# A change to a kernel

A Trainium2 kernel in Tile for eight cores. Each change is traced through the code before it is run; then its result is given, and at the end why.

## The inputs

From the reference program:

~~~python
D_MODEL = 2048
BATCH = 1
SEQ = 1024
DEPTH = 1
PLE_DIM = 256
ATTN_WIDTH = D_MODEL // 2
POOL_WIDTH = D_MODEL - ATTN_WIDTH
HEAD_DIM = 64
N_HEADS = ATTN_WIDTH // HEAD_DIM
N_KV_HEADS = max(1, N_HEADS // 8)
KV_GROUP = N_HEADS // N_KV_HEADS
WINDOW = 128
BLOCK = WINDOW
POOL_WINDOWS = (2, 4, 8, 16)
N_POOL_GROUPS = len(POOL_WINDOWS)
POOL_GROUP_DIM = POOL_WIDTH // N_POOL_GROUPS
REL_BUCKETS = 32
REL_MAX_DIST = 128
LN_EPS = 1e-5
DEEPNORM_ALPHA = (2.0 * DEPTH) ** 0.25
DEEPNORM_BETA = (8.0 * DEPTH) ** -0.25
Q_COLS = N_HEADS * HEAD_DIM
KV_COLS = N_KV_HEADS * HEAD_DIM
SPLIT_SIZES = (Q_COLS, KV_COLS, KV_COLS, ATTN_WIDTH, POOL_WIDTH, POOL_WIDTH)
SPLIT_POINTS = tuple(int(c) for c in np.cumsum(SPLIT_SIZES)[:-1])
IN_COLS = int(sum(SPLIT_SIZES))
kernel_name = "hymba_swa_sink_pool_deepnorm"
_drawn_inputs = setup_float32
def setup_float32(seed: int = 0) -> dict:
    key = jax.random.key(0)
    ks = jax.random.split(key, 14)
    f32 = jnp.float32
    x = jax.random.normal(ks[0], (BATCH, SEQ, D_MODEL), f32)
    p = jax.random.normal(ks[1], (DEPTH, BATCH, SEQ, PLE_DIM), f32)
    w_in = jax.random.normal(ks[2], (DEPTH, D_MODEL, IN_COLS), f32) * D_MODEL ** -0.5
    b_in = jax.random.normal(ks[3], (DEPTH, IN_COLS), f32) * 0.02
    w_out = jax.random.normal(ks[4], (DEPTH, D_MODEL, D_MODEL), f32) * (D_MODEL ** -0.5 * DEEPNORM_BETA)
    attn_sinks = jax.random.normal(ks[5], (DEPTH, N_HEADS), f32) * 0.5
    rel_bias = jax.random.normal(ks[6], (REL_BUCKETS, N_HEADS), f32) * 0.1
    w_pool = jax.random.normal(ks[7], (DEPTH, N_POOL_GROUPS, POOL_GROUP_DIM, POOL_GROUP_DIM), f32) * POOL_GROUP_DIM ** -0.5
    pool_scale = 1.0 + 0.1 * jax.random.normal(ks[8], (DEPTH, POOL_WIDTH), f32)
    w_ple = jax.random.normal(ks[9], (DEPTH, PLE_DIM, D_MODEL), f32) * PLE_DIM ** -0.5
    w_gate_ple = jax.random.normal(ks[10], (DEPTH, D_MODEL, D_MODEL), f32) * D_MODEL ** -0.5
    ln_gain = 1.0 + 0.02 * jax.random.normal(ks[11], (DEPTH, D_MODEL), f32)
    ln_bias = 0.02 * jax.random.normal(ks[12], (DEPTH, D_MODEL), f32)
    return {"x": x, "p": p, "w_in": w_in, "b_in": b_in, "w_out": w_out,
            "attn_sinks": attn_sinks, "rel_bias": rel_bias, "w_pool": w_pool,
            "pool_scale": pool_scale, "w_ple": w_ple, "w_gate_ple": w_gate_ple,
            "ln_gain": ln_gain, "ln_bias": ln_bias}
def setup_float32(seed=0):
    import zlib
    import numpy as np
    out = dict(_drawn_inputs(seed))
    spreads = {}
    factors = {'b_in': 8.0,
     'attn_sinks': 61.315,
     'rel_bias': 26.333,
     'pool_scale': 3.58,
     'ln_gain': 8.44,
     'ln_bias': 8.442}
    for name, (base, spread) in spreads.items():
        noise = np.random.default_rng([zlib.crc32(name.encode()), seed]).standard_normal(out[name].shape)
        drawn = base * np.exp(spread * noise) if base else spread * noise
        out[name] = __import__('jax').numpy.asarray(drawn.astype(out[name].dtype))
    for name, factor in factors.items():
        out[name] = (out[name] * factor).astype(out[name].dtype)
    return out
def setup_inputs():
    return {k: jnp.asarray(v).astype(jnp.bfloat16) for k, v in setup_float32(0).items()}
~~~

## The kernel

This version passes the check below.

~~~python
import numpy as np
import ml_dtypes
import concourse.bass as bass
import concourse.mybir as mybir
from concourse.libnrt import (
    PhysicalAddress,
    get_dma_mask_from_physical,
    logical_to_physical_core_id,
)
from concourse.kernels.custom_comms.operand import DstId, remote_transfer
BF = mybir.dt.bfloat16
F32 = mybir.dt.float32
ACT = mybir.ActivationFunctionType
ALU = mybir.AluOpType
AX = mybir.AxisListType
ALPHA = float(2.0**0.25)
NEG = -1e30
COL4 = ("core_b", "hbm")
OQ, OKV, OG, OU, OP = 0, 1024, 1280, 2304, 3328
C_A, C_A0, C_AP, C_AH, C_PEN, C_M, C_W = 0, 128, 256, 272, 288, 290, 418
def input_shard_spec():
    return {
        "x": (None, "core_a", None),
        "p": (None, None, "core_a", None),
        "w_out": (None, None, COL4),
        "w_gate_ple": (None, None, COL4),
        "w_ple": (None, None, COL4),
        "ln_gain": (None, COL4),
        "ln_bias": (None, COL4),
        "attn_sinks": (None, COL4),
        "rel_bias": (None, COL4),
        "w_pool": (None, COL4, None, None),
        "pool_scale": (None, COL4),
    }
def _constants():
    tab = np.zeros((8, 128, C_W), np.float32)
    t = np.arange(128)
    for pid in range(8):
        r, c = divmod(pid, 4)
        w = 2 ** (c + 1)
        lag = t[None, :] - t[:, None]
        inside = (lag >= 0) & (lag < w)
        eye = np.eye(128)
        main = inside / w - eye
        first = inside / np.minimum(t + 1, w)[None, :] - eye
        lagp = lag + 128
        prev = ((lagp >= 0) & (lagp < w)) / w
        tab[pid, :, C_A : C_A + 128] = main
        tab[pid, :, C_A0 : C_A0 + 128] = first if r == 0 else main
        tab[pid, :, C_AP : C_AP + 16] = prev[:, :16]
        tab[pid, :, C_AH : C_AH + 16] = prev[:, :16] * (r == 1)
        tab[pid, :, C_PEN] = NEG if r == 0 else 0.0
        tab[pid, :, C_M : C_M + 128] = lag >= 0
    return tab.astype(ml_dtypes.bfloat16)
def _onehot():
    d = np.arange(384) - 127
    ok = (d >= 0) & (d < 128)
    df = np.maximum(d, 1).astype(np.float32)
    large = 16 + (np.log(df / np.float32(16)) / np.float32(np.log(8.0)) * np.float32(16)).astype(np.int32)
    b = np.where(d < 16, np.maximum(d, 0), np.minimum(large, 31))
    oh = np.zeros((33, 384), np.float32)
    oh[np.where(ok, b, 32), np.arange(384)] = 1.0
    return oh.astype(ml_dtypes.bfloat16)
def _routes(arm, targets, most=16):
    src = int(arm) % 128
    first = arm.logical - arm.logical % 8
    free, per, res = 0xFFFF, min(most, 16 // len(targets)), []
    for t in targets:
        phys = logical_to_physical_core_id(first + t, arm.node_id_4, trn_type="TRN2")
        ok = get_dma_mask_from_physical(src, phys) & free
        mask = sum(1 << e for e in [e for e in range(16) if ok >> e & 1][:per])
        free &= ~mask
        pa = PhysicalAddress.from_phys(phys)
        res.append((t, DstId(rid=pa.rid, pnc=pa.pnc), mask))
    return res
def kernel(tc, ins, outs):
    nc = tc.nc
    out = outs[0]
    PE, V, S, G, SP = nc.tensor, nc.vector, nc.scalar, nc.gpsimd, nc.sync
    pid = nc.partition_id(
        [mybir.EngineType.DVE, mybir.EngineType.Activation, mybir.EngineType.Pool, mybir.EngineType.SP]
    )
    c4 = pid % 4
    r2 = pid // 4
    hk = c4 // 2
    sp_pid = SP.partition_id()
    x, p, w_in, b_in = ins["x"], ins["p"], ins["w_in"], ins["b_in"]
    cst_d = nc.inline_tensor(_constants(), name="core_tables")
    oh_d = nc.inline_tensor(_onehot(), name="bucket_onehot")
    l_d = nc.dram_tensor("hankel_lines", [4, 384], BF)
    with (
        tc.sbuf_pool(name="sb", bufs=1) as sb,
        tc.sbuf_pool(name="wk", bufs=2) as wk,
        tc.psum_pool(name="ps", bufs=1) as ps,
    ):
        def acc(name="acc"):
            return ps.tile([128, 512], F32, name=name, tag="acc", bufs=4)
        def tp(name="tp"):
            return ps.tile([128, 1024], BF, name=name, tag="tp", bufs=2)
        kv_all = sb.tile([128, 9, 256], BF, name="kv_all")
        uh_all = sb.tile([128, 8, 256], BF, name="uh_all")
        bT = sb.tile([128, 8, 512], BF, name="bT")
        aT = [sb.tile([128, 8, 256], BF, name=f"aT{h}") for h in range(2)]
        st_all = [sb.tile([128, 8, 12 if i > 2 else 6], F32, name=f"st_all{i}") for i in range(5)]
        obuf = [sb.tile([128, 2, 4, 512], BF, name=f"obuf{i}") for i in range(3)]
        obuf += [sb.tile([128, 2048], BF, name=f"obuf{i}") for i in (3, 4)]
        o34 = [sb.tile([128, 256], BF, name=f"o{i}") for i in (3, 4)]
        pT2 = sb.tile([128, 8, 128], BF, name="pT2")
        spare = sb.tile([128, 6, 2], BF, name="spare")
        V.memset(spare[:], 0.0)
        shared = [spare[:, 1:6, :], kv_all[:, 1:9, :], uh_all[96:128], bT[:]] + [t[:] for t in aT + st_all + obuf + [pT2]]
        with (
            tc.collective(replica_groups=[list(range(8))], shared_outs=shared, sems=22) as cc,
            tc.manual_schedule(),
        ):
            s_kv, s_uh, s_b, s_a0, s_a1 = cc.sems[:5]
            s_a = [s_a0, s_a1]
            s_st = cc.sems[5:10]
            s_o = [cc.sems[10 + 2 * i : 12 + 2 * i] for i in range(5)]
            s_p = cc.sems[21]
            s_l = cc.sems[20]
            ident_t = sb.tile([128, 128], BF, name="ident")
            ident = ident_t[:]
            V.memset(ident, 1.0)
            G.affine_select(
                out=ident, in_=ident, compare_op=ALU.is_equal, fill=0.0, base=0, pattern=[[-1, 128]], channel_multiplier=1
            )
            wz = sb.tile([128, 512], BF, name="wz", tag="t1")
            V.memset(wz[:], 0.0)
            warm = acc("warm")
            for _ in range(5):
                PE.matmul(warm[:], lhsT=wz[:, 0:128], rhs=wz[:], start=True, stop=True)
            xn = sb.tile([128, 4, 2048], BF, name="xn", tag="big")
            wkv = sb.tile([128, 16, 256], BF, name="wkv", tag="w1")
            wu = sb.tile([128, 16, 256], BF, name="wu", tag="w2")
            wgp = sb.tile([128, 16, 256], BF, name="wgp")
            wq = sb.tile([128, 16, 256], BF, name="wq")
            wg = sb.tile([128, 16, 256], BF, name="wg")
            xv = x[0].rearrange("(i p) d -> p i d", p=128)
            wv = w_in[0].rearrange("(k p) n -> p k n", p=128)
            def ld_w(eng, t, col, k0, k1):
                eng.dma_start(out=t[:, k0:k1, :], in_=wv[:, k0:k1, col])
            def ld_x(a0, a1, eng=SP):
                eng.dma_start(out=xn[:, :, a0:a1], in_=xv[:, :, a0:a1])
            ucol = bass.ds(c4 * 256 + OU, 256)
            ld_x(0, 256)
            ld_x(256, 512, S)
            ld_w(SP, wu, ucol, 0, 4)
            ld_x(512, 768)
            ld_x(768, 1024)
            ld_w(SP, wu, ucol, 4, 8)
            ld_x(1024, 1280)
            ld_x(1280, 1536)
            oh = sb.tile([128, 384], BF, name="oh")
            V.memset(oh[:], 0.0)
            SP.dma_start(out=oh[0:33], in_=oh_d[:, :])
            relb = sb.tile([128, 128], BF, name="relb")
            V.memset(relb[:], 0.0)
            V.memset(relb[32:33, 0:4], NEG)
            SP.dma_start(out=relb[0:32, 0:4], in_=ins["rel_bias"][:, :])
            ld_w(SP, wu, ucol, 8, 12)
            ld_x(1536, 1792)
            ld_x(1792, 2048)
            ld_w(SP, wkv, bass.ds(OKV, 256), 0, 8)
            ld_w(SP, wu, ucol, 12, 16)
            kvb = sb.tile([128, 256], BF, name="kvb")
            SP.dma_start(out=kvb[:], in_=b_in[0:1, OKV : OKV + 256].broadcast_to([128, 256]))
            ld_w(SP, wkv, bass.ds(OKV, 256), 8, 16)
            for k in (0, 8):
                ld_w(SP, wq, bass.ds(c4 * 256 + OQ, 256), k, k + 8)
            cst = sb.tile([128, C_W], BF, name="cst")
            SP.dma_start(out=cst[:], in_=cst_d[bass.ds(pid, 1)].rearrange("o p f -> (o p) f"))
            cols = sb.tile([128, 8], BF, name="cols")
            for n, off in ((0, OQ), (2, OG), (4, OP)):
                SP.dma_start(
                    out=cols[:, n : n + 2],
                    in_=b_in[0, bass.ds(c4 * 256 + off, 256)].rearrange("(j p) -> p j", p=128),
                )
            SP.dma_start(out=cols[:, 6:8], in_=ins["pool_scale"][0].rearrange("(j p) -> p j", p=128))
            sink = sb.tile([128, 4], BF, name="sink")
            SP.dma_start(out=sink[:], in_=ins["attn_sinks"][0:1, :].broadcast_to([128, 4]))
            V.memset(kv_all[:, 0, :], 0.0)
            mhalf = sb.tile([128, 1], F32, name="mhalf")
            V.memset(mhalf[:], -0.5)
            xT = sb.tile([128, 16, 512], BF, name="xT")
            xTo = sb.tile([128, 16, 128], BF, name="xTo", tag="t4")
            up = [acc("up0"), acc("up1")]
            def xpose(g):
                t = tp("xtp")
                for kk in range(2):
                    kd = 2 * g + kk
                    for i in range(4):
                        o = kk * 512 + i * 128
                        PE.transpose(t[:, o : o + 128], xn[:, i, kd * 128 : (kd + 1) * 128], ident)
                dst = xT[:, 2 * g : 2 * g + 2, :]
                src = t[:].rearrange("p (k t) -> p k t", k=2)
                if g % 2 == 0:
                    V.tensor_copy(out=dst, in_=src)
                else:
                    S.copy(out=dst, in_=src)
                G.tensor_copy(out=xTo[:, 2 * g : 2 * g + 2, :], in_=xT[:, 2 * g : 2 * g + 2, bass.ds(c4 * 128, 128)])
            def umm(g):
                for k in (2 * g, 2 * g + 1):
                    for i in range(4):
                        PE.matmul(
                            up[i // 2][:, (i % 2) * 256 : (i % 2) * 256 + 256],
                            lhsT=xT[:, k, i * 128 : (i + 1) * 128],
                            rhs=wu[:, k, :],
                            start=k == 0 and i % 2 == 0,
                            stop=k == 15,
                            skip_group_check=True,
                        )
            for g in range(8):
                xpose(g)
                if g > 0:
                    umm(g - 1)
                if g == 5:
                    lp = acc("lp")
                    PE.matmul(lp[:, 0:384], lhsT=relb[:], rhs=oh[:], start=True, stop=True)
                    ls = sb.tile([4, 384], BF, name="ls")
                    V.tensor_copy(out=ls[:], in_=lp[0:4, 0:384])
                    SP.dma_start(out=l_d[:, :], in_=ls[:])
                    bias = sb.tile([128, 4, 256], BF, name="bias")
                    l_ap = l_d[:, :]
                    SP.dma_start(
                        out=bias[:],
                        in_=bass.AP(tensor=l_ap.tensor, offset=l_ap.offset, ap=[[1, 128], [384, 4], [1, 256]]),
                    )
            kvp = acc("kvp")
            for k in range(16):
                if k == 8:
                    umm(7)
                PE.matmul(kvp[:, 0:256], lhsT=xTo[:, k, :], rhs=wkv[:, k, :], start=k == 0, stop=k == 15)
            kvo = sb.tile([128, 256], BF, name="kvo")
            V.tensor_add(out=kvo[:], in0=kvp[:, 0:256], in1=kvb[:])
            inc = cc.remote_dma_broadcast_einops(
                kv_all[:, 1:9, :], kvo[:], remote_sem=s_kv, repeat="R p f -> S p R f"
            )
            cc.wait_inc(s_kv, inc, acquire=[kv_all[:, 1:9, :]])
            u = sb.tile([128, 4, 256], BF, name="u")
            for h2 in (1, 0):
                S.copy(out=u[:, 2 * h2 : 2 * h2 + 2, :], in_=up[h2][:].rearrange("p (i n) -> p i n", i=2))
            inc = cc.remote_dma_broadcast_einops(
                uh_all[96:128], u[96:128, 3, :], remote_sem=s_uh, repeat="R p f -> S p R f"
            )
            cc.wait_inc(s_uh, inc, acquire=[uh_all[96:128]])
            gain = sb.tile([128, 512], BF, name="gain")
            G.dma_start(out=gain[:], in_=ins["ln_gain"][0:1, :].broadcast_to([128, 512]))
            lnb = sb.tile([128, 512], BF, name="lnb", tag="t1")
            G.dma_start(out=lnb[:], in_=ins["ln_bias"][0:1, :].broadcast_to([128, 512]))
            for k in (0, 8):
                ld_w(SP, wg, bass.ds(c4 * 256 + OG, 256), k, k + 8)
            wpool = sb.tile([128, 2, 256], BF, name="wpool")
            SP.dma_start(out=wpool[:], in_=ins["w_pool"][0, 0].rearrange("(k p) n -> p k n", p=128))
            for k in (0, 8):
                ld_w(SP, wgp, bass.ds(c4 * 256 + OP, 256), k, k + 8)
            wgate = sb.tile([128, 16, 512], BF, name="wgate", tag="big")
            woutb = sb.tile([128, 8, 512], BF, name="woutb", tag="w1")
            wouta = sb.tile([128, 8, 512], BF, name="wouta", tag="w2")
            wple = sb.tile([128, 2, 512], BF, name="wple")
            xr = sb.tile([128, 4, 512], BF, name="xr", tag="t4")
            wgv = ins["w_gate_ple"][0].rearrange("(k p) n -> p k n", p=128)
            wov = ins["w_out"][0].rearrange("(k p) n -> p k n", p=128)
            SP.dma_start(out=wple[:], in_=ins["w_ple"][0].rearrange("(k p) n -> p k n", p=128))
            pn = sb.tile([128, 256], BF, name="pn")
            SP.dma_start(out=pn[:], in_=p[0, 0, bass.ds(c4 * 128, 128), :])
            SP.dma_start(out=xr[:, 0:3], in_=xv[:, 0:3, bass.ds(c4 * 512, 512)])
            for hh in range(2):
                SP.dma_start(
                    out=xr[hh * 64 : hh * 64 + 64, 3, :].rearrange("p (x d) -> p x d", x=2),
                    in_=x[0, 384:512, bass.ds(c4 * 512 + hh * 256, 256)].rearrange("(x r) d -> r x d", x=2),
                )
            for k in (0, 8):
                SP.dma_start(out=wgate[:, k : k + 8, :], in_=wgv[:, k : k + 8, :])
            SP.dma_start(out=woutb[:], in_=wov[:, 8:16, :])
            SP.dma_start(out=wouta[:], in_=wov[:, 0:8, :])
            colf = sb.tile([128, 8], F32, name="colf")
            V.tensor_copy(out=colf[:], in_=cols[:])
            hcol = sb.tile([128, 8], F32, name="hcol")
            V.tensor_scalar_mul(out=hcol[:], in0=cols[:], scalar1=0.5)
            sinkf = sb.tile([128, 4], F32, name="sinkf")
            V.tensor_copy(out=sinkf[:], in_=sink[:])
            def proj(w, j, name):
                a = acc(name)
                for k in range(16):
                    PE.matmul(a[:], lhsT=w[:, k, j * 128 : (j + 1) * 128], rhs=xT[:, k, :], start=k == 0, stop=k == 15)
                return a
            def silu_a(a, n):
                th = wk.tile([128, 512], BF, name="th")
                S.activation(out=th[:], in_=a[:], func=ACT.Tanh, bias=hcol[:, n : n + 1], scale=0.5)
                hb = wk.tile([128, 512], F32, name="hb", tag="f512", bufs=3)
                S.activation(out=hb[:], in_=a[:], func=ACT.Identity, bias=hcol[:, n : n + 1], scale=0.5)
                return th, hb
            def silu_b(th, hb, dst):
                V.scalar_tensor_tensor(out=dst, in0=th[:], scalar=1.0, in1=hb[:], op0=ALU.add, op1=ALU.mult)
            qT = sb.tile([128, 2, 512], BF, name="qT")
            def qproj(j):
                a = proj(wq, j, "q")
                V.tensor_scalar(
                    out=qT[:, j, :], in0=a[:], scalar1=colf[:, j : j + 1], scalar2=0.125, op0=ALU.add, op1=ALU.mult
                )
            ksel = sb.tile([128, 5, 2, 64], BF, name="ksel")
            vsel = sb.tile([128, 5, 64], BF, name="vsel")
            for d in range(2):
                V.tensor_copy(out=ksel[:, :, d, :], in_=kv_all[:, bass.ds(r2 * 4, 5), bass.ds(hk * 64, 64)])
            V.tensor_copy(out=vsel[:], in_=kv_all[:, bass.ds(r2 * 4, 5), bass.ds(hk * 64 + 128, 64)])
            qproj(0)
            kT = sb.tile([128, 640], BF, name="kT")
            t = tp("ktp")
            for j in range(5):
                PE.transpose(t[:, j * 128 : (j + 1) * 128], ksel[:, j].rearrange("p a d -> p (a d)"), ident)
            V.tensor_copy(out=kT[:], in_=t[:, 0:640])
            bias0 = sb.tile([128, 4, 256], BF, name="bias0")
            V.tensor_copy(out=bias0[:, :, 0:128], in_=bias[:, :, 0:128])
            V.tensor_scalar(
                out=bias0[:, :, 128:256],
                in0=bias[:, :, 128:256],
                scalar1=cst[:, C_PEN : C_PEN + 1],
                scalar2=None,
                op0=ALU.add,
            )
            uh = sb.tile([128, 256], BF, name="uh")
            V.memset(uh[:], 0.0)
            V.tensor_copy(out=uh[96:128, :], in_=uh_all[96:128, bass.ds(c4, 1), :].rearrange("p o f -> p (o f)"))
            qproj(1)
            sg = sb.tile([128, 2, 512], BF, name="sg")
            sgp = sb.tile([128, 2, 512], BF, name="sgp")
            ao = [sb.tile([128, 2, 256], BF, name=f"ao{h}") for h in range(2)]
            prs = {}
            pTs = {}
            def scores(i):
                bb = bias0 if i == 0 else bias
                sc = [ps.tile([128, 2, 256], F32, name="sc", tag="sc", bufs=2) for _ in range(2)]
                for h in range(4):
                    lo = (h % 2) * 64
                    PE.matmul(
                        sc[h % 2][:, h // 2, :],
                        lhsT=qT[lo : lo + 64, h // 2, i * 128 : (i + 1) * 128],
                        rhs=kT[lo : lo + 64, i * 128 : i * 128 + 256],
                        start=True,
                        stop=True,
                    )
                ss = wk.tile([128, 4, 256], F32, name="ss")
                mx = wk.tile([128, 4], F32, name="mx")
                nm = wk.tile([128, 4], F32, name="nm")
                for h in range(4):
                    V.tensor_tensor_reduce(
                        out=ss[:, h, :],
                        in0=sc[h % 2][:, h // 2, :],
                        in1=bb[:, h, ::-1],
                        scale=1.0,
                        scalar=sinkf[:, h : h + 1],
                        op0=ALU.add,
                        op1=ALU.max,
                        accum_out=mx[:, h : h + 1],
                    )
                    if h % 2:
                        pair = slice(h - 1, h + 1)
                        V.tensor_scalar_mul(out=nm[:, pair], in0=mx[:, pair], scalar1=-1.0)
                        V.tensor_max(out=ss[:, pair, 0:128], in0=ss[:, pair, 0:128], in1=ss[:, pair, 128:256])
                prs[i] = ss, mx, nm
            def softmax(i):
                ss, mx, nm = prs[i]
                es = wk.tile([128, 4], F32, name="es")
                V.tensor_sub(out=es[:], in0=sinkf[:], in1=mx[:])
                den = wk.tile([128, 4], F32, name="den")
                pr = wk.tile([128, 4, 128], BF, name="pr")
                for h in range(4):
                    S.activation(
                        out=pr[:, h, :], in_=ss[:, h, 0:128], func=ACT.Exp, bias=nm[:, h : h + 1], accum_out=den[:, h : h + 1]
                    )
                S.activation(out=es[:], in_=es[:], func=ACT.Exp)
                prs[i] = (pr, den, es)
            def normal(i):
                pr, den, es = prs[i]
                V.tensor_add(out=den[:], in0=den[:], in1=es[:])
                rd = wk.tile([128, 4], F32, name="rd")
                V.reciprocal(out=rd[:], in_=den[:])
                for h in range(4):
                    V.tensor_scalar(
                        out=pr[:, h, :], in0=pr[:, h, :], scalar1=rd[:, h : h + 1], scalar2=None, op0=ALU.mult
                    )
                prs[i] = pr
            def step(i, w, j, n, dst, before=(), after=()):
                a = proj(w, j, "g")
                for f in before:
                    f()
                scores(i)
                t = silu_a(a, n)
                softmax(i)
                silu_b(*t, dst)
                for f in after:
                    f()
                normal(i)
            def transp(i):
                pc = prs[i]
                t = tp("ptp")
                for h in range(4):
                    PE.transpose(t[:, h * 128 : h * 128 + 128], pc[:, h, :], ident)
                pT = wk.tile([128, 3, 4, 128], BF, name="pT")
                S.copy(out=pT[:, 2], in_=t[:, 0:512].rearrange("p (h q) -> p h q", h=4))
                mask = cst[:, C_M : C_M + 128].rearrange("p (o q) -> p o q", o=1).broadcast_to([128, 4, 128])
                G.tensor_tensor(out=pT[:, 1], in0=pT[:, 2], in1=mask, op=ALU.mult)
                G.tensor_sub(out=pT[:, 0], in0=pT[:, 2], in1=pT[:, 1])
                pTs[i] = pT
            def pv(i):
                pT = pTs[i]
                av = acc("av")
                for h in range(4):
                    lo = (h % 2) * 64
                    for kk in range(2):
                        PE.matmul(
                            av[lo : lo + 64, (h // 2) * 128 : (h // 2) * 128 + 128],
                            lhsT=vsel[:, i + kk, :],
                            rhs=pT[:, kk, h, :],
                            start=kk == 0,
                            stop=kk == 1,
                        )
                V.tensor_tensor(
                    out=ao[i // 2][:, :, (i % 2) * 128 : (i % 2) * 128 + 128],
                    in0=av[:, 0:256].rearrange("p (j q) -> p j q", j=2),
                    in1=sg[:, :, i * 128 : (i + 1) * 128],
                    op=ALU.mult,
                )
            def gather(src, dst, sem):
                for arm in tc.SwitchCoreId([mybir.EngineType.Pool], n=256):
                    rk = arm.logical % 8
                    c = rk % 4
                    cc.remote_dma_fused(
                        [
                            remote_transfer(
                                dst_ids=[d],
                                dma_engine_mask=m,
                                remote_sem=sem.sem,
                                src=src[:],
                                dst=dst[:, 2 * c : 2 * c + 2, :],
                            )
                            for _, d, m in _routes(arm, range(rk - c, rk - c + 4))
                        ]
                    )
                cc.wait_inc(sem, 16, acquire=[dst[:]])
            res = sb.tile([128, 4, 512], F32, name="res")
            def rowmm(dst, terms, i):
                for n, (lhs, rhs) in enumerate(terms):
                    se = dict(start=n == 0, stop=n == len(terms) - 1)
                    if i < 3:
                        PE.matmul(dst[:], lhsT=lhs, rhs=rhs, **se)
                        continue
                    for hh in range(2):
                        PE.matmul(
                            dst[hh * 64 : hh * 64 + 64, 0:256], lhsT=lhs, rhs=rhs[:, hh * 256 : hh * 256 + 256], **se
                        )
            def rows(i):
                return slice(i * 128, i * 128 + 128) if i < 3 else slice(i * 64 + 192, i * 64 + 256)
            def width(i):
                return 512 if i < 3 else 256
            def cell(t, i):
                return t[:, i, :] if i < 3 else t[:, 3, i * 256 - 768 : i * 256 - 512]
            def gate(i):
                parts = gate_a(i)
                gate_b(i, *parts)
                gate_c(i, *parts)
            def gate_a(i):
                ts, w = rows(i), width(i)
                gp_ = acc("gate")
                rowmm(gp_, [(xT[:, k, ts], wgate[:, k, :]) for k in range(16)], i)
                pp = acc("ple")
                blk, t0 = ts.start // 128, ts.start % 128
                rowmm(pp, [(pT2[:, 2 * blk + k, t0 : t0 + ts.stop - ts.start], wple[:, k, :]) for k in range(2)], i)
                th = wk.tile([128, 512], F32, name="gth", tag="f512", bufs=3)[:, 0:w]
                S.activation(out=th, in_=gp_[:, 0:w], func=ACT.Tanh, scale=0.5)
                return th, pp[:, 0:w]
            def gate_b(i, th, pp):
                V.scalar_tensor_tensor(out=th, in0=th, scalar=1.0, in1=pp, op0=ALU.add, op1=ALU.mult)
            def gate_c(i, th, pp):
                V.scalar_tensor_tensor(out=cell(res, i), in0=cell(xr, i), scalar=ALPHA, in1=th, op0=ALU.mult, op1=ALU.add)
            step(0, wg, 0, 2, sg[:, 0, :])
            step(1, wg, 1, 3, sg[:, 1, :])
            pTo = sb.tile([128, 2, 128], BF, name="pTo")
            t = tp("petp")
            for k in range(2):
                PE.transpose(t[:, k * 128 : k * 128 + 128], pn[:, k * 128 : (k + 1) * 128], ident)
            S.mul(out=pTo[:], in_=t[:, 0:256].rearrange("p (k t) -> p k t", k=2), mul=0.5)
            gather(pTo, pT2, s_p)
            step(2, wgp, 0, 4, sgp[:, 0, :], [lambda: transp(0)])
            diff = sb.tile([128, 2, 512], BF, name="diff")
            def pool_diff():
                for ch in range(2):
                    dp = ps.tile([128, 512], F32, name="dp", tag="tp", bufs=2)
                    cs = slice(ch * 128, ch * 128 + 128)
                    for i in range(4):
                        o = i * 128
                        am = C_A0 if i == 0 else C_A
                        PE.matmul(dp[:, o : o + 128], lhsT=u[:, i, cs], rhs=cst[:, am : am + 128], start=True, stop=False)
                        ex = uh[:, cs] if i == 0 else u[:, i - 1, cs]
                        ea = C_AH if i == 0 else C_AP
                        PE.matmul(dp[:, o : o + 16], lhsT=ex, rhs=cst[:, ea : ea + 16], start=False, stop=True)
                    V.tensor_copy(out=diff[:, ch, :], in_=dp[:])
            step(3, wgp, 1, 5, sgp[:, 1, :], [lambda: transp(1), lambda: pv(0)], [pool_diff])
            gate(0)
            transp(2)
            pv(1)
            gather(ao[0], aT[0], s_a[0])
            bo = sb.tile([128, 2, 512], BF, name="bo")
            for j in range(2):
                mp = acc("mp")
                for ch in range(2):
                    PE.matmul(
                        mp[:], lhsT=wpool[:, ch, j * 128 : (j + 1) * 128], rhs=diff[:, ch, :], start=ch == 0, stop=ch == 1
                    )
                V.scalar_tensor_tensor(
                    out=bo[:, j, :], in0=mp[:], scalar=colf[:, 6 + j : 7 + j], in1=sgp[:, j, :], op0=ALU.mult, op1=ALU.mult
                )
            gather(bo, bT, s_b)
            gate(1)
            transp(3)
            gate(2)
            pv(2)
            pv(3)
            gather(ao[1], aT[1], s_a[1])
            gain3 = sb.tile([128, 256], BF, name="gain3")
            lnb3 = sb.tile([128, 256], BF, name="lnb3")
            for hh in range(2):
                q = slice(hh * 64, hh * 64 + 64)
                c = slice(hh * 256, hh * 256 + 256)
                V.tensor_copy(out=gain3[q], in_=gain[q, c])
                V.tensor_copy(out=lnb3[q], in_=lnb[q, c])
            ys = {}
            stats_done = {}
            def outproj(i):
                ts, w = rows(i), width(i)
                y = wk.tile([128, 512], F32, name="y")[:, 0:w]
                st = wk.tile([128, 6], F32, name="st")
                op_ = ps.tile([128, 512], F32, name="op", tag="sc", bufs=2)
                a1 = slice(ts.start % 256, ts.start % 256 + ts.stop - ts.start)
                rowmm(
                    op_,
                    [(bT[:, k, ts], woutb[:, k, :]) for k in range(8)]
                    + [(aT[ts.start // 256][:, k, a1], wouta[:, k, :]) for k in range(8)],
                    i,
                )
                V.tensor_add(out=y, in0=op_[:, 0:w], in1=cell(res, i))
                stats_done[i] = V.bn_stats(out=st[:, 0:6], in_=y)
                inc = cc.remote_dma_broadcast_einops(
                    st_all[i][:, :, 0:6], st[:], remote_sem=s_st[i], repeat="R p f -> S p R f"
                )
                for hh in range(2 if i > 2 else 0):
                    inc += cc.remote_dma_broadcast_einops(
                        st_all[i][64 - hh * 64 : 128 - hh * 64, :, 6:12],
                        st[hh * 64 : hh * 64 + 64, :],
                        remote_sem=s_st[i],
                        repeat="R p f -> S p R f",
                    )
                cc.wait_inc(s_st[i], inc, acquire=[st_all[i][:]])
                ys[i] = y
            zs = {}
            def norm(i):
                norm_a(i)
                norm_b(i)
            def norm_a(i):
                y, w = ys[i], width(i)
                n = 12 if i > 2 else 6
                ga, lb = (gain, lnb) if i < 3 else (gain3, lnb3)
                mv = wk.tile([128, 2], F32, name="mv")
                V.bn_aggr(out=mv[:], in_=st_all[i][:].rearrange("p c s -> p (c s)")[:, bass.ds(r2 * (4 * n), 4 * n)])
                ve = wk.tile([128, 1], F32, name="ve")
                V.tensor_scalar_add(out=ve[:], in0=mv[:, 1:2], scalar1=1e-5)
                rs = wk.tile([128, 1], F32, name="rs")
                G.tensor_tensor(out=rs[:], in0=ve[:], in1=mhalf[:], op=ALU.pow)
                z = wk.tile([128, 512], F32, name="z", tag="f512", bufs=3)[:, 0:w]
                V.scalar_tensor_tensor(out=z, in0=y, scalar=mv[:, 0:1], in1=ga[:], op0=ALU.subtract, op1=ALU.mult)
                zs[i] = z, rs, lb
            def norm_b(i):
                z, rs, lb = zs[i]
                o = obuf[i][:, 0, 0, :] if i < 3 else o34[i - 3][:]
                V.scalar_tensor_tensor(out=o, in0=z, scalar=rs[:], in1=lb[:], op0=ALU.mult, op1=ALU.add)
                for arm in tc.SwitchCoreId([mybir.EngineType.Pool], n=256):
                    rk = arm.logical % 8
                    r, c = divmod(rk, 4)
                    ((_, d, m),) = _routes(arm, [0], 8)
                    if i > 2:
                        q = slice(r * 64, r * 64 + 64)
                        engines = [e for e in range(16) if m >> e & 1]
                        moves = [
                            (
                                o[hh * 64 : hh * 64 + 64],
                                obuf[i][q, (c * 2 + hh) * 256 : (c * 2 + hh + 1) * 256],
                                sum(1 << e for e in engines[hh * 4 : hh * 4 + 4]),
                            )
                            for hh in range(2)
                        ]
                    elif rk:
                        moves = [(o, obuf[i][:, r, c, :], m)]
                    else:
                        moves = [(spare[:, 0, :], spare[:, 1 + i, :], m)]
                    cc.remote_dma_fused(
                        [
                            remote_transfer(dst_ids=[d], dma_engine_mask=mm, remote_sem=s_o[i][r].sem, src=src, dst=dst)
                            for src, dst, mm in moves
                        ],
                        local_sem=s_l,
                    )
                    if rk == 0:
                        got = [obuf[i][:, 0, 1:4, :], obuf[i][:, 1]] if i < 3 else [obuf[i][0:64, :], obuf[i][64:128, :]]
                        for r in range(2):
                            cc.wait_inc(s_o[i][r], 4 * 8, acquire=[got[r]])
            ov = out[0].rearrange("(r i p) d -> i r p d", r=2, p=128)
            def store(i, r, eng, rank, after=None):
                if i < 3:
                    dst, src = ov[i, r].rearrange("p (c d) -> p c d", c=4), obuf[i][:, r]
                else:
                    dst, src = ov[3, r, i * 64 - 192 : i * 64 - 128, :], obuf[i][r * 64 : r * 64 + 64, :]
                with tc.If(rank == 0):
                    ins_ = eng.dma_start(out=dst, in_=src)
                    if after is not None:
                        tc.add_manual_dep(
                            ins_.ins,
                            after.ins.name,
                            mybir.DependencyInfo(mybir.DependencyClass.Sync, mybir.DependencyReason.DATA),
                            reason="the last statistics go first",
                        )
            outproj(0)
            norm(0)
            store(0, 0, SP, sp_pid)
            store(0, 1, SP, sp_pid)
            outproj(1)
            norm(1)
            store(1, 0, SP, sp_pid)
            store(1, 1, SP, sp_pid)
            outproj(2)
            norm(2)
            store(2, 0, SP, sp_pid)
            store(2, 1, SP, sp_pid)
            gate(3)
            outproj(3)
            parts = gate_a(4)
            norm_a(3)
            gate_b(4, *parts)
            gate_c(4, *parts)
            norm_b(3)
            outproj(4)
            store(3, 0, SP, sp_pid, stats_done[4])
            store(3, 1, SP, sp_pid, stats_done[4])
            norm(4)
            store(4, 0, SP, sp_pid)
            store(4, 1, S, pid)
            sent = [t[:, 0, 0, :] for t in obuf[:3]] + [t[:] for t in o34]
            cc.wait_inc(s_l, 5 * 8, acquire_for_writing=sent, block_collective=True)
~~~

## The check

Each version is built for the chip and then run in the instruction-level simulator with its race detector on. The run must end, and the outputs must be finite and agree with the reference within bounds. A version can fail by a data race, a semaphore race, a deadlock, NaN or inf, wrong values, a read of memory that it has not written, or a refusal by the build. The simulator fills memory that was never written with NaN and refuses most reads of bytes that still belong to an earlier tile. Tile gives a tile its slot at its first write; tiles of one tag take their slots in the order in which the code first writes them, while other ready work may be reordered; a deadlock over slots is found when the kernel is built.

## Change 1, to the kernel above

~~~diff
--- before.py
+++ after.py
@@ -17,7 +17,8 @@
 NEG = -1e30
 COL4 = ("core_b", "hbm")
 OQ, OKV, OG, OU, OP = 0, 1024, 1280, 2304, 3328
-C_A, C_A0, C_AP, C_AH, C_PEN, C_M, C_W = 0, 128, 256, 272, 288, 290, 418
+C_PEN, C_M, C_W = 0, 2, 130
+F_STEP, F_INV, F_HALO, F_CORR, F_W = 0, 3, 4, 8, 24
 def input_shard_spec():
     return {
         "x": (None, "core_a", None),
@@ -34,24 +35,18 @@
     }
 def _constants():
     tab = np.zeros((8, 128, C_W), np.float32)
+    num = np.zeros((8, 128, F_W), np.float32)
     t = np.arange(128)
     for pid in range(8):
         r, c = divmod(pid, 4)
         w = 2 ** (c + 1)
-        lag = t[None, :] - t[:, None]
-        inside = (lag >= 0) & (lag < w)
-        eye = np.eye(128)
-        main = inside / w - eye
-        first = inside / np.minimum(t + 1, w)[None, :] - eye
-        lagp = lag + 128
-        prev = ((lagp >= 0) & (lagp < w)) / w
-        tab[pid, :, C_A : C_A + 128] = main
-        tab[pid, :, C_A0 : C_A0 + 128] = first if r == 0 else main
-        tab[pid, :, C_AP : C_AP + 16] = prev[:, :16]
-        tab[pid, :, C_AH : C_AH + 16] = prev[:, :16] * (r == 1)
         tab[pid, :, C_PEN] = NEG if r == 0 else 0.0
-        tab[pid, :, C_M : C_M + 128] = lag >= 0
-    return tab.astype(ml_dtypes.bfloat16)
+        tab[pid, :, C_M : C_M + 128] = t[None, :] >= t[:, None]
+        num[pid, :, F_STEP : F_STEP + 3] = [w >= 4, w >= 8, w >= 16]
+        num[pid, :, F_INV] = 1.0 / w
+        num[pid, :, F_HALO] = r == 1
+        num[pid, :, F_CORR : F_CORR + 16] = w / np.minimum(t[:16] + 1, w) if r == 0 else 1.0
+    return tab.astype(ml_dtypes.bfloat16), num
 def _onehot():
     d = np.arange(384) - 127
     ok = (d >= 0) & (d < 128)
@@ -85,7 +80,9 @@
     hk = c4 // 2
     sp_pid = SP.partition_id()
     x, p, w_in, b_in = ins["x"], ins["p"], ins["w_in"], ins["b_in"]
-    cst_d = nc.inline_tensor(_constants(), name="core_tables")
+    tab, num = _constants()
+    cst_d = nc.inline_tensor(tab, name="core_tables")
+    num_d = nc.inline_tensor(num, name="core_numbers")
     oh_d = nc.inline_tensor(_onehot(), name="bucket_onehot")
     l_d = nc.dram_tensor("hankel_lines", [4, 384], BF)
     with (
@@ -98,7 +95,7 @@
         def tp(name="tp"):
             return ps.tile([128, 1024], BF, name=name, tag="tp", bufs=2)
         kv_all = sb.tile([128, 9, 256], BF, name="kv_all")
-        uh_all = sb.tile([128, 8, 256], BF, name="uh_all")
+        uh_all = sb.tile([128, 8, 2, 16], F32, name="uh_all")
         bT = sb.tile([128, 8, 512], BF, name="bT")
         aT = [sb.tile([128, 8, 256], BF, name=f"aT{h}") for h in range(2)]
         st_all = [sb.tile([128, 8, 12 if i > 2 else 6], F32, name=f"st_all{i}") for i in range(5)]
@@ -108,7 +105,7 @@
         pT2 = sb.tile([128, 8, 128], BF, name="pT2")
         spare = sb.tile([128, 6, 2], BF, name="spare")
         V.memset(spare[:], 0.0)
-        shared = [spare[:, 1:6, :], kv_all[:, 1:9, :], uh_all[96:128], bT[:]] + [t[:] for t in aT + st_all + obuf + [pT2]]
+        shared = [spare[:, 1:6, :], kv_all[:, 1:9, :], uh_all[:], bT[:]] + [t[:] for t in aT + st_all + obuf + [pT2]]
         with (
             tc.collective(replica_groups=[list(range(8))], shared_outs=shared, sems=22) as cc,
             tc.manual_schedule(),
@@ -170,6 +167,8 @@
                 ld_w(SP, wq, bass.ds(c4 * 256 + OQ, 256), k, k + 8)
             cst = sb.tile([128, C_W], BF, name="cst")
             SP.dma_start(out=cst[:], in_=cst_d[bass.ds(pid, 1)].rearrange("o p f -> (o p) f"))
+            nums = sb.tile([128, F_W], F32, name="nums")
+            SP.dma_start(out=nums[:], in_=num_d[bass.ds(pid, 1)].rearrange("o p f -> (o p) f"))
             cols = sb.tile([128, 8], BF, name="cols")
             for n, off in ((0, OQ), (2, OG), (4, OP)):
                 SP.dma_start(
@@ -201,12 +200,12 @@
                 G.tensor_copy(out=xTo[:, 2 * g : 2 * g + 2, :], in_=xT[:, 2 * g : 2 * g + 2, bass.ds(c4 * 128, 128)])
             def umm(g):
                 for k in (2 * g, 2 * g + 1):
-                    for i in range(4):
+                    for j in range(2):
                         PE.matmul(
-                            up[i // 2][:, (i % 2) * 256 : (i % 2) * 256 + 256],
-                            lhsT=xT[:, k, i * 128 : (i + 1) * 128],
-                            rhs=wu[:, k, :],
-                            start=k == 0 and i % 2 == 0,
+                            up[j][:],
+                            lhsT=wu[:, k, j * 128 : (j + 1) * 128],
+                            rhs=xT[:, k, :],
+                            start=k == 0,
                             stop=k == 15,
                             skip_group_check=True,
                         )
@@ -237,13 +236,14 @@
                 kv_all[:, 1:9, :], kvo[:], remote_sem=s_kv, repeat="R p f -> S p R f"
             )
             cc.wait_inc(s_kv, inc, acquire=[kv_all[:, 1:9, :]])
-            u = sb.tile([128, 4, 256], BF, name="u")
-            for h2 in (1, 0):
-                S.copy(out=u[:, 2 * h2 : 2 * h2 + 2, :], in_=up[h2][:].rearrange("p (i n) -> p i n", i=2))
+            us = sb.tile([128, 2, 2, 528], F32, name="us", tag="t6")
+            u, sums = us[:, 0], us[:, 1]
+            for j in range(2):
+                S.copy(out=u[:, j, 16:528], in_=up[j][:])
             inc = cc.remote_dma_broadcast_einops(
-                uh_all[96:128], u[96:128, 3, :], remote_sem=s_uh, repeat="R p f -> S p R f"
+                uh_all[:], u[:, :, 512:528], remote_sem=s_uh, repeat="R p j t -> S p R j t"
             )
-            cc.wait_inc(s_uh, inc, acquire=[uh_all[96:128]])
+            cc.wait_inc(s_uh, inc, acquire=[uh_all[:]])
             gain = sb.tile([128, 512], BF, name="gain")
             G.dma_start(out=gain[:], in_=ins["ln_gain"][0:1, :].broadcast_to([128, 512]))
             lnb = sb.tile([128, 512], BF, name="lnb", tag="t1")
@@ -319,10 +319,41 @@
                 scalar2=None,
                 op0=ALU.add,
             )
-            uh = sb.tile([128, 256], BF, name="uh")
-            V.memset(uh[:], 0.0)
-            V.tensor_copy(out=uh[96:128, :], in_=uh_all[96:128, bass.ds(c4, 1), :].rearrange("p o f -> p (o f)"))
+            V.tensor_scalar(
+                out=u[:, :, 0:16],
+                in0=uh_all[:, bass.ds(c4, 1)].rearrange("p o j t -> p (o j) t"),
+                scalar1=nums[:, F_HALO : F_HALO + 1],
+                scalar2=None,
+                op0=ALU.mult,
+            )
+            V.tensor_add(out=sums[:, :, 1:528], in0=u[:, :, 1:528], in1=u[:, :, 0:527])
+            def widen(n):
+                k = 2 << n
+                V.scalar_tensor_tensor(
+                    out=sums[:, :, k:528][:, :, ::-1],
+                    in0=sums[:, :, 0 : 528 - k][:, :, ::-1],
+                    scalar=nums[:, F_STEP + n : F_STEP + n + 1],
+                    in1=sums[:, :, k:528][:, :, ::-1],
+                    op0=ALU.mult,
+                    op1=ALU.add,
+                )
+            widen(0)
             qproj(1)
+            widen(1)
+            widen(2)
+            for j in range(2):
+                V.tensor_tensor(
+                    out=sums[:, j, 16:32], in0=sums[:, j, 16:32], in1=nums[:, F_CORR : F_CORR + 16], op=ALU.mult
+                )
+            diff = sb.tile([128, 2, 512], BF, name="diff")
+            V.scalar_tensor_tensor(
+                out=diff[:],
+                in0=sums[:, :, 16:528],
+                scalar=nums[:, F_INV : F_INV + 1],
+                in1=u[:, :, 16:528],
+                op0=ALU.mult,
+                op1=ALU.subtract,
+            )
             sg = sb.tile([128, 2, 512], BF, name="sg")
             sgp = sb.tile([128, 2, 512], BF, name="sgp")
             ao = [sb.tile([128, 2, 256], BF, name=f"ao{h}") for h in range(2)]
@@ -439,7 +470,7 @@
                         ]
                     )
                 cc.wait_inc(sem, 16, acquire=[dst[:]])
-            res = sb.tile([128, 4, 512], F32, name="res")
+            res = sb.tile([128, 4, 512], F32, name="res", tag="t6")
             def rowmm(dst, terms, i):
                 for n, (lhs, rhs) in enumerate(terms):
                     se = dict(start=n == 0, stop=n == len(terms) - 1)
@@ -483,20 +514,7 @@
             S.mul(out=pTo[:], in_=t[:, 0:256].rearrange("p (k t) -> p k t", k=2), mul=0.5)
             gather(pTo, pT2, s_p)
             step(2, wgp, 0, 4, sgp[:, 0, :], [lambda: transp(0)])
-            diff = sb.tile([128, 2, 512], BF, name="diff")
-            def pool_diff():
-                for ch in range(2):
-                    dp = ps.tile([128, 512], F32, name="dp", tag="tp", bufs=2)
-                    cs = slice(ch * 128, ch * 128 + 128)
-                    for i in range(4):
-                        o = i * 128
-                        am = C_A0 if i == 0 else C_A
-                        PE.matmul(dp[:, o : o + 128], lhsT=u[:, i, cs], rhs=cst[:, am : am + 128], start=True, stop=False)
-                        ex = uh[:, cs] if i == 0 else u[:, i - 1, cs]
-                        ea = C_AH if i == 0 else C_AP
-                        PE.matmul(dp[:, o : o + 16], lhsT=ex, rhs=cst[:, ea : ea + 16], start=False, stop=True)
-                    V.tensor_copy(out=diff[:, ch, :], in_=dp[:])
-            step(3, wgp, 1, 5, sgp[:, 1, :], [lambda: transp(1), lambda: pv(0)], [pool_diff])
+            step(3, wgp, 1, 5, sgp[:, 1, :], [lambda: transp(1), lambda: pv(0)])
             gate(0)
             transp(2)
             pv(1)
~~~

### Trace

1. Inventory of the diff.
   - Constants: `C_A`…`C_AH` go; `C_PEN=0, C_M=2, C_W=130`. A new fp32 table `num` has 24 columns.
   - `uh_all` becomes `[128, 8, 2, 16]` F32, and the whole of it enters `shared`.
   - `nums` is a new SBUF tile, loaded from `num_d` on SP.
   - `umm` swaps operands: two matmuls of 512 columns per `k` instead of four of 256.
   - `us` is `[128, 2, 2, 528]` F32, tag `t6`. `u` is half 0 and `sums` half 1. The halo broadcast on `s_uh` now sends `u[:, :, 512:528]`.
   - `uh` goes; a halo scale, a `tensor_add`, three `widen` calls, a correction and a new `diff` arrive on VectorE.
   - `res` takes tag `t6`. `pool_diff` and its `dp` tiles (tag `tp`) are removed.

2. Tables. `tab` keeps only the penalty and the causal mask. The remaining readers are `cst[:, C_PEN : C_PEN + 1]` and `cst[:, C_M : C_M + 128]`, with 2+128=130=`C_W`. In `num`, columns 0–2 hold steps, 3 holds 1/w, 4 the halo flag, and 8–23 the correction. Columns 5–7 stay zero from `np.zeros`. `nums` is written in full by its DMA before use, and its fp32 pointer scalars suit VectorE.

3. `umm`. For k=0, j=0: `lhsT=wu[:, 0, 0:128]` is 128 by 128, `rhs=xT[:, 0, :]` is 128 by 512, and the output `up[0][:]` is 512 fp32, exactly one 2 KiB bank. `start=k == 0` opens each bank's only group. The Trainium skill's PSUM page says `first_mm` clears the bits of the whole bank × quadrants; here no second group lives in `up[0]` or `up[1]`. At k=7 both banks accumulate; k=15 (issued inside the `kvp` loop at k==8) closes them. `kvp` is another `acc` tile. The result is channel on partition, token on free, and `S.copy(out=u[:, j, 16:528], in_=up[j][:])` places 512 tokens at 16…527. Shapes and flags agree.

4. Halo exchange. Does every receiver take the right tail? The source is `[128, 2, 16]`, and the destination slot per rank is `[128, 2, 16]`, so the einops pattern `R p j t -> S p R j t` matches. `bass.ds(c4, 1)` picks ranks 0–3, the first token half with the same channel group. Rank r=1 multiplies by 1, rank r=0 by 0. `cc.wait_inc(s_uh, inc, acquire=[uh_all[:]])` precedes the read. Sixteen tokens cover the fifteen that w=16 needs.

5. Which bytes of `u` and `sums` are written before `widen(0)`?
   - `u[:, :, 0:16]` is written by the halo `tensor_scalar`, `u[:, :, 16:528]` by the two copies. `u` is complete.
   - `V.tensor_add(out=sums[:, :, 1:528], in0=u[:, :, 1:528], in1=u[:, :, 0:527])` writes indices 1…527 of `sums`.
   - Index 0 of each `sums[:, j]` has no writer. No memset of `us` is printed, and `us` is the first tile of tag `t6`; `res` comes later.

6. Reads of `widen(0)`: n=0, k=2. The output is `sums[:, :, 2:528]`, `in1` the same, and `in0=sums[:, :, 0:526]`, reversed. First trip: output 527, `in0` 525. Middle: output 264, `in0` 262. Last: output 2, `in0` 0. That last trip reads `sums[:, j, 0]`, for j=0 and j=1, on all 128 partitions: 4 bytes each that nothing has written. In the slot those are bytes 4224 and 6336. The flag multiplies rather than selects, so on cores with w=2 the product 0×NaN is still NaN. `sums[:, j, 2]` therefore becomes NaN on every core.

7. Is the in-place overlap a separate fault? Outputs descend, so when output t is written, the later reads touch only t−1 and below, or t−k−1 and below. No read meets a written element. The instruction has two SBUF tensor inputs in fp32, and the skill's VectorE page limits 2×_2P to single-source ops, so the halves-at-once order does not apply. The reversal keeps the arithmetic right.

8. How far does the NaN run? `widen(1)`, k=4, reads `in0` 0…523: index 0 again, and index 2; outputs 4 and 6 become NaN. `widen(2)`, k=8, reads 0, 2, 4, 6: outputs 8, 10, 12, 14. Output 16 uses index 8 as `widen(1)` left it, which is built from indices 8, 6, 4 and 2 of the first `tensor_add`, all valid. The correction reads 16…31 and `diff` reads 16…527, so final outputs stay finite. The unwritten read and NaN scratch nevertheless occur.

9. Arithmetic of the kept range. After the three flagged steps index 16+t holds the sum of w tokens. The correction scales the first 16 by w/min(t+1, w) on r=0, then 1/w and minus `u` follow. This equals the old `main`/`first` tables, and `diff[:, ch, token]` keeps its layout for `wpool`.

10. Tag `t6`. `us` takes 2·2·528·4=8448 bytes and `res` 8192. The last use of `us` by VectorE is `diff`; `res` is first written in `gate_c(0)`, later on the same queue. Could the broadcast still be reading `u[:, :, 512:528]` then? The wait on `s_uh` covers arrivals here, not sends elsewhere. What local completion the helper attaches is not shown in the kernel's code, so no finding rests on it. Space shrinks: the old `u` and `uh` go and `us` shares with `res`.

11. Removed `pool_diff`. Its two `dp` tiles leave tag `tp`; the other `tp` tiles keep their order, each consumed by a copy or, for `petp`, by `S.mul`. `diff` is written earlier, before `mp` reads it. The new VectorE work waits on the halo at the same place the old `uh` copy did, and no send depends on what follows there, so no cycle appears.

12. Weighing. The matmul swap, halo, overlap and sharing show no certain fault. The one certain fault, on every core and schedule, is `widen(0)` reading `sums[:, :, 0]` before any write; the NaN appears only as its consequence and never reaches an output. The forecast is a failure as a read of never-written memory, with a NaN on the way as the nearest alternative label, and a pass only if scratch NaN goes unexamined.

Verdict before the run: it reads memory that it has not written, or goes out of bounds (chance of passing: 13 in 100).

### Result

The version read memory that it had not written, or went out of bounds.

~~~text
concourse.bass_interp.WorkerFailure: Worker process crashed during simulation: 1 (exit code 1), 2 (exit code 1), 3 (exit code 1)
Worker 1 raised RuntimeError: Attempt to read data for sbuf tensor us_344 (id: 46) accessed memory that's partially uninitialized
(The other workers' errors are in this exception's `raised`, and on stderr.)
~~~

## Trying a fix

Steps 5 and 6 found this fault: `us_344` is the `us` tile, and the partially uninitialized part is `sums[:, :, 0]`. A repair can supply a finite value there before `widen(0)`. One memset also covers the index 0 reads of `widen(1)` and `widen(2)`.

~~~diff
--- before.py
+++ after.py
@@ -327,4 +327,5 @@
                 op0=ALU.mult,
             )
+            V.memset(sums[:, :, 0:1], 0.0)
             V.tensor_add(out=sums[:, :, 1:528], in0=u[:, :, 1:528], in1=u[:, :, 0:527])
             def widen(n):
~~~

With index 0 zeroed, every byte of `u` and `sums` has a writer before its reader. Outputs from index 16 onward never draw on index 0, so their values stay as intended. The memset adds no space and no count. What remains open is what the first fault hid: `res` overwriting the broadcast source in slot `t6`. The reused `st` source of the same helper suggests that its local reads are tracked, so a pass is likely. Chance of passing: 87 in 100.

The patched version passed the check.

The run confirms that the one added `V.memset` lets every printed read of `us` pass; the patched version was not run on a chip. It gives the unwritten bytes a value and keeps the whole change, for one more VectorE write. Because no kept output draws on index 0, the memset changes no output: it meets the check's rule and mends no wrong value. Starting the shifted reads of `widen` above index 0 would also mend it. The forecast's view that the helper tracks its local reads is a guess, and the pass agrees with it.

## Why change 1 failed

The rule comes from the check: a VectorE read such as `widen`'s may touch only bytes that have been written through its own tile, even where the result is thrown away. Before the change the shifts were in the matmul tables, `V.memset(uh[:], 0.0)` filled the whole halo tile, and the copies filled `u`.

On a chip (not run) the stale value would reach only indices 2, 4, 6, then 8, 10, 12 and 14. `diff` reads 16 to 527, and index 16 takes index 8 before that is overwritten. By the code the outputs would be unharmed; only the checker objects.

The trace in hindsight. Steps 5 and 6 decided it, and the byte offsets in step 6 hold.

Three steps overstate the run. Step 6, "therefore becomes NaN on every core", step 8, "NaN scratch nevertheless occur", and step 12, "the NaN appears only as its consequence": the simulator refused the read, so this run formed no such product. Step 8's list of tainted indices and its finding that 16 to 527 stay clean are right.

The pass of the patched version, which keeps the swapped `umm`, the halo and the sharing of `t6`, leaves no fault reported there. Step 10 left the send's reading of `us` open; the patched version has the same code and the simulator reported nothing. Step 11's "no send depends on what follows there" is false as written: `gather(bo, bT, s_b)` sends `bo`, which is computed from `diff`. No cycle arises because the halo send reads only the copies of `up`, which need nothing from the halo.

To carry over. For every shifted read of a buffer, compare the whole range of indices it touches with the ranges that earlier writes cover, even where the elements outside them cannot reach the result. Here it was the lowest index that had no writer.
